# A change to a kernel

A Trainium2 kernel in Tile. Each change is traced through the code before it is run; then its result is given, and at the end why.

## The inputs

From the reference program:

~~~python
D_MODEL = 1024
BATCH = 1
SEQ = 256
DEPTH = 1
N_HEADS_DIL = 6
N_HEADS_MOBA = 6
N_HEADS_MEM = 4
N_HEADS_MIX = N_HEADS_DIL + N_HEADS_MOBA + N_HEADS_MEM
HEAD_DIM = D_MODEL // N_HEADS_MIX
W_DIL = N_HEADS_DIL * HEAD_DIM
W_MOBA = N_HEADS_MOBA * HEAD_DIM
W_MEM = N_HEADS_MEM * HEAD_DIM
MIX_WIDTH = W_DIL + W_MOBA + W_MEM
IN_WIDTH = 3 * W_DIL + 3 * W_MOBA + W_MEM
DIL_CONFIGS = ((128, 1), (512, 4), (2048, 16))
BAND_BLOCK = 128
MOBA_BLOCK = 256
MOBA_TOPK = 3
MOBA_QBLOCK = 128
MEM_LEN = 256
PEER_HEADS = 8
PEER_NKEYS = 128
PEER_EXPERTS = PEER_NKEYS * PEER_NKEYS
PEER_TOPK = 16
PEER_DKEY = 256
PEER_CHUNK = 128
RMS_EPS = 1e-6
NEG_INF = -1e30
DEPTH_2 = 2
CHUNK = 64
Q_BLOCK = 128
EPS = 1e-6
HEAD_DIM_2 = 64
FOX_HEADS = 8
FOX_W = FOX_HEADS * HEAD_DIM_2
SB_HEADS = 8
SB_W = SB_HEADS * HEAD_DIM_2
MLA_HEADS = 8
MLA_Q_RANK = 384
MLA_KV_RANK = 256
MLA_NOPE = 64
MLA_ROPE = 32
MLA_V = 64
MLA_W = MLA_HEADS * MLA_V
ROPE_BASE = 10000.0
N_BRANCH = 3
def setup_inputs(seed=0):
    out = dict(first_inputs(seed))
    for name, value in second_inputs(seed + 1).items():
        if name != "x":
            out[name + "_2"] = value
    return out
def setup_inputs(seed=0):
    import zlib
    import numpy as np
    out = dict(_drawn_inputs(seed))
    spreads = {}
    factors = {'qg_dil': 4.753,
     'kg_dil': 4.646,
     'qg_moba': 3.911,
     'kg_moba': 4.167,
     'qg_mem': 4.331,
     'kg_mem': 3.908,
     'g_memtok': 3.229,
     'og_dil': 3.725,
     'og_moba': 3.534,
     'og_mem': 4.26,
     'g_ffn': 2.944,
     'g_mix_2': 2.832,
     'b_ada_2': 5.403,
     'g_mla_q_2': 8.0,
     'w_mla_uq_2': 2.874,
     'g_mla_kv_2': 8.0}
    for name, (base, spread) in spreads.items():
        noise = np.random.default_rng([zlib.crc32(name.encode()), seed]).standard_normal(out[name].shape)
        drawn = base * np.exp(spread * noise) if base else spread * noise
        out[name] = jnp.asarray(drawn.astype(out[name].dtype))
    for name, factor in factors.items():
        out[name] = (out[name] * factor).astype(out[name].dtype)
    return out
~~~

## The kernel

This version passes the check below. Parts that the changes do not touch are left out, as marked.

~~~python
import math
from contextlib import ExitStack
import numpy as np
import concourse.bass as bass
import concourse.tile as tile
from concourse import mybir
from concourse._compat import with_exitstack
F32 = mybir.dt.float32
F32R = mybir.dt.float32r
I32 = mybir.dt.int32
U32 = mybir.dt.uint32
AF = mybir.ActivationFunctionType
OP = mybir.AluOpType
PSUM = bass.MemoryType.PSUM
P = 128
T = 256
D = 1024
DT = 8
EPS = 1e-6
BIG = -1.0e30
NEXP = 128
NTOP = 16
PH = 8
FF = 22
DEPTH_2 = 2
SPLIT = 96
NX = T + 2
NEARLY = 7
COLS = {}
def _col(name, n):
    COLS[name] = (sum(w for _, w in COLS.values()), n)
for _n, _w in (
    ("g_mix", 8), ("og", 8), ("g_ffn", 8), ("g_memtok", 8),
    ("qd", 1), ("kd", 1), ("qb", 1), ("kb", 1), ("qm", 1), ("km", 1),
    ("g_mix2_0", 8), ("g_mix2_1", 8), ("g_ffn2_0", 8), ("g_ffn2_1", 8),
    ("g_mq_0", 3), ("g_mq_1", 3), ("g_mkv_0", 2), ("g_mkv_1", 2),
# ... lines 37 to 40 left out
NCOLS = sum(w for _, w in COLS.values())
class Stream:
    def __init__(self, k, src, chunk=1024):
        self.k, self.src, self.chunk = k, src, chunk
        self.width = src.shape[0] // P
        self.cur = None
    def get(self, col, n):
        c = col // self.chunk
        if self.cur != c:
            lo = c * self.chunk
            w = min(self.chunk, self.width - lo)
            piece = self.src[lo * P:(lo + w) * P].rearrange("(p c) -> p c", p=P)
            self.h, self.l = self.k.load_split(piece, w)
            self.cur = c
        o = col - c * self.chunk
        return self.h[:, o:o + n], self.l[:, o:o + n]
class Rms:
    def __init__(self, k, width, ones, n, ss=None, pre=True):
        self.k, self.width, self.ones, self.n, self.i = k, width, ones, n, 0
        self.pre = pre and n > 2 and ones is not None
        self.ss = k.psN.tile([P, T], F32, tag="ss", name="ss") if ss is None else ss
    def add(self, ap):
        nc, tmp, i, n = self.k.nc, self.k.tmp, self.i, self.n
        self.i += 1
        if self.pre and i == 0:
            self.acc = tmp.tile([P, T], F32, tag="sa", name="sa", bufs=1)
            nc.scalar.activation(self.acc, ap, AF.Square)
            return
        sq = tmp.tile([P, T], F32, tag="sq", name="sq", bufs=2)
        nc.scalar.activation(sq, ap, AF.Square)
        if self.pre and i < n - 1:
            nc.gpsimd.tensor_tensor(self.acc, self.acc, sq, OP.add)
            return
        if self.pre:
            self.last = sq
        else:
            nc.tensor.matmul(self.ss, self.ones, sq, start=i == 0, stop=i == n - 1)
    def finish(self, tag="nr", rows=P):
        nc, tmp = self.k.nc, self.k.tmp
        if self.pre:
            nc.tensor.matmul(self.ss, self.ones, self.acc, start=True, stop=False)
            nc.tensor.matmul(self.ss, self.ones, self.last, start=False, stop=True)
        y = tmp.tile([P, T], F32, tag="ny", name="ny", bufs=2)
        a = tmp.tile([P, T], F32, tag="na", name="na", bufs=2)
        full = tmp.tile([P, T], F32, tag=tag, name="nr", bufs=2)
        ss, y, a, r = (t[:rows] for t in (self.ss, y, a, full))
        nc.scalar.activation(y, ss, AF.Ln, scale=1.0 / self.width, bias=self.k.eps[:rows])
        nc.scalar.activation(y, y, AF.Exp, scale=-0.5)
        nc.vector.scalar_tensor_tensor(a, ss, self.width * EPS, y, OP.add, OP.mult)
        nc.vector.scalar_tensor_tensor(a, a, -0.5 / self.width, y, OP.mult, OP.mult)
        nc.vector.scalar_tensor_tensor(r, a, 1.5, y, OP.add, OP.mult)
        return full
class Norm:
    def __init__(self, k, pool, x, a, sh=None, ss=None, pre=True):
        self.k, self.x, self.a, self.sh = k, x, a, sh
        nc = k.nc
        self.rms = Rms(k, D, k.ones, DT, ss, pre)
        self.xh = pool.tile([P, DT, NX], F32R, tag="xh", name="xh")
        self.xl = pool.tile([P, DT, NX], F32R, tag="xl", name="xl")
        self.n = T if sh is None else NX
        if sh is not None:
            wide = sh.unsqueeze(2).to_broadcast([P, DT, 2])
            nc.vector.tensor_copy(self.xh[:, :, T:NX], wide)
            nc.vector.tensor_tensor(self.xl[:, :, T:NX], wide, self.xh[:, :, T:NX].bitcast(F32), OP.subtract)
    def add(self, i):
        k, nc = self.k, self.k.nc
        x, a, h = self.x[:, i], self.a[:, i:i + 1], self.xh[:, i, 0:T]
        nc.scalar.activation(h, x, AF.Copy, scale=a)
        nc.vector.scalar_tensor_tensor(self.xl[:, i, 0:T], x, a, h.bitcast(F32), OP.mult, OP.subtract)
        self.rms.add(self.x[:, i])
    def finish(self):
        self.r = self.rms.finish("nrx")
    def early(self, s, m):
        k = self.k
        if m < 3:
            ps = k.psA.tile([P, 512], F32, tag="mt", name="mt")
        else:
            pool, tag = (k.psO, "po") if m == 3 else (k.psS, "s") if m < 6 else (k.psT, "tp")
            ps = pool.tile([P, 512], F32, tag=tag, name="mt")
        for i in range(DT):
            wh, wl = s.get((m * DT + i) * P, P)
            k.mm3(ps[:, :self.n], wh, wl, self.xh[:, i, :self.n], self.xl[:, i, :self.n], i == 0, i == DT - 1)
        return ps
    def head(self, s, n, at):
        out = []
        for m in range(n):
            if m == at:
                self.finish()
            out.append(self.early(s, m))
        return out
    def fix(self, ps, out):
        nc = self.k.nc
        nc.vector.tensor_tensor(out, ps[:, 0:T], self.r, OP.mult)
        if self.sh is not None:
            nc.vector.tensor_scalar(out, out, ps[:, T:T + 1], None, OP.add)
        return out
    def fixed(self, early, uh, ul):
        out = [self.k.tmp.tile([P, T], F32, tag="fx", name="fx", bufs=NEARLY) for _ in early]
        self.fix(early[0], out[0])
        self.full(uh, ul)
        for e, o in zip(early[1:], out[1:]):
            self.fix(e, o)
        return out
    def full(self, uh, ul):
        k, nc = self.k, self.k.nc
        for i in range(DT):
            u = k.tmp.tile([P, T], F32, tag="u", name="u", bufs=2)
            nc.vector.scalar_tensor_tensor(u, self.x[:, i], self.a[:, i:i + 1], self.r, OP.mult, OP.mult)
            if self.sh is None:
                last = k.split(uh[:, i], ul[:, i], u)
            else:
                b = self.sh[:, i:i + 1]
                nc.scalar.activation(uh[:, i], u, AF.Identity, bias=b)
                last = nc.vector.scalar_tensor_tensor(ul[:, i], u, b, uh[:, i].bitcast(F32), OP.add, OP.subtract)
        return last.ins
class Ada:
    def __init__(self, k, l, cond):
        self.k, self.l, self.cond, self.i, self.wait = k, l, cond, 0, None
    def step(self, w):
        k, i = self.k, self.i
        self.flush()
        if i == 48:
            return False
        t = w[i % len(w)]
        with k.tc.issue_after(k.last_load):
            k.nc.sync.dma_start(t, k.a[f"ada_{self.l}"][i * P:(i + 1) * P])
        self.wait, self.i = (t, i), i + 1
        return True
    def flush(self):
        k, nc, mod = self.k, self.k.nc, self.k.mod[self.l]
        if self.wait is None:
            return
        (t, i), self.wait = self.wait, None
        with k.tc.issue_after(k.last_low):
            nc.vector.scalar_tensor_tensor(t, t, 1.0, self.cond, OP.mult, OP.mult, accum_out=mod[:, i:i + 1])
        if i == 47:
            nc.vector.tensor_add(mod, mod, k.gains(f"b_ada_{self.l}"))
class Final:
    def __init__(self, k, pool):
        self.k = k
        self.rms = Rms(k, D, k.ones, DT)
        self.xa = pool.tile([P, DT, T], F32, name="xa")
    def add(self, i):
        k = self.k
        k.nc.vector.tensor_scalar(self.xa[:, i], k.X[:, i], k.col("g_final", i), None, OP.mult)
        self.rms.add(k.X[:, i])
    def finish(self):
        self.r = self.rms.finish()
class Kern:
    def __init__(self, tc, a, dbg=None):
        self.tc, self.nc, self.a, self.dbg = tc, tc.nc, a, dbg
    def pool(self, ctx, name, bufs=1, psum=False, side="left"):
        kw = dict(name=name, bufs=bufs, reuse_waits="tile", side=side)
        if psum:
            kw["space"] = PSUM
        return ctx.enter_context(self.tc.tile_pool(**kw))
    def load_split(self, src, w):
        nc = self.nc
        raw = self.wp.tile([P, 1024], F32, tag="raw", name="raw", bufs=4)
        self.last_load = nc.sync.dma_start(raw[:, :w], src).ins
        h = self.wp.tile([P, 1024], F32R, tag="wh", name="wh", bufs=3)
        nc.scalar.activation(h[:, :w], raw[:, :w], AF.Copy)
        l = self.wp.tile([P, 1024], F32R, tag="wl", name="wl", bufs=3)
        c = w * 3 // 4
        self.last_low = nc.vector.tensor_sub(l[:, :c], raw[:, :c], h[:, :c].bitcast(F32)).ins
        nc.gpsimd.tensor_tensor(l[:, c:w], raw[:, c:w], h[:, c:w].bitcast(F32), OP.subtract)
        return h, l
    def col(self, name, i=0, rows=slice(0, P)):
        o, _ = COLS[name]
        return self.cols[rows, o + i:o + i + 1]
    def mm3(self, out, wh, wl, xh, xl, start, stop):
        mm = self.nc.tensor.matmul
        mm(out, wh, xh, start=start, stop=False)
        mm(out, wh, xl, start=False, stop=False)
        mm(out, wl, xh, start=False, stop=stop)
    def mtile(self, s, m, nk, xh, xl, base=0):
        ps = self.psA.tile([P, T], F32, tag="mt", name="mt")
        for k in range(nk):
            wh, wl = s.get((base + m * nk + k) * P, P)
            self.mm3(ps, wh, wl, xh[:, k], xl[:, k], k == 0, k == nk - 1)
        return ps
    def vproj(self, s, nk, n, xh, xl, v, base=0):
        nc = self.nc
        ps = [self.psA.tile([P, 512], F32, tag="mt", name="vt") for _ in range(2)]
# ... lines 225 to 234 left out
    def split(self, h, l, src):
        nc = self.nc
        nc.scalar.activation(h, src, AF.Copy)
        return nc.vector.tensor_sub(l, src, h.bitcast(F32))
    def norm_split(self, xs, r, gain, hs, ls):
        nc = self.nc
        for i, x in enumerate(xs):
            u = self.tmp.tile([P, T], F32, tag="u", name="u", bufs=2)
            nc.vector.scalar_tensor_tensor(u, x, gain(i), r, OP.mult, OP.mult)
            self.split(hs[:, i], ls[:, i], u)
    def attn(self, q, k, v, vc, out, prow, bias, scale):
        nc = self.nc
        s = self.psS.tile([P, 512], F32, tag="s", name="s")
        p = self.tmp.tile([P, 512], F32, tag="p", name="p", bufs=3)
        st = self.tmp.tile([P, 4], F32, tag="st", name="st", bufs=3)
# ... lines 250 to 269 left out
        rd = self.tmp.tile([P, 2], F32, tag="rd", name="rd", bufs=3)
# ... lines 271 to 273 left out
        tp = self.psT.tile([P, 512], F32, tag="tp", name="tp")
        for j, (kb, qb) in enumerate(blk):
# ... lines 276 to 278 left out
        pt = self.tmp.tile([P, 512], F32, tag="pt", name="pt", bufs=2)
# ... lines 280 to 286 left out
    def dump(self, name, ap):
        if self.dbg is not None and name in self.a:
            self.nc.sync.dma_start(self.a[name], ap)
    def run(self):
        nc, a = self.nc, self.a
        with ExitStack() as ctx:
            st = self.pool(ctx, "st")
            self.X = st.tile([P, DT, T], F32, name="X")
            self.xv = a["x"].rearrange("p (n t) -> p n t", n=DT)
            self.cols = st.tile([P, NCOLS], F32, name="cols")
            nc.sync.dma_start(self.cols, a["cols"])
            nc.sync.dma_start(self.X[:, 0:2], self.xv[:, 0:2])
            self.ones = st.tile([P, P], F32, name="ones")
            nc.vector.memset(self.ones, 1.0)
            sq = st.tile([P, 2, P], F32, name="sqc")
            self.ident, self.iota = (sq[:, i] for i in range(2))
            self.sqc = sq
            self.mod = [st.tile([P, 48], F32, name=f"mod{l}") for l in range(DEPTH_2)]
            self.eps = st.tile([P, 1], F32, name="eps")
# ... lines 306 to 309 left out
            self.pre = self.pool(early, "pre", side="right").tile([P, 6, T], F32, name="pre")
# ... lines 311 to 315 left out
    def gains(self, name):
        o, n = COLS[name]
        return self.cols[:, o:o + n]
    def new_u(self, pool):
        self.uh = pool.tile([P, DT, T], F32R, tag="uh", name="uh")
        self.ul = pool.tile([P, DT, T], F32R, tag="ul", name="ul")
    def tables(self, name):
        return self.tc.keep_in_program_order(self.nc.scalar.preload_act_table_set(name)).ins
    def layer1_mix(self):
        nc, a = self.nc, self.a
        with ExitStack() as ctx:
# ... lines 327 to 330 left out
            self.psO = self.pool(ctx, "psO1", 1, True)
            self.tmp = self.pool(ctx, "tmp1")
            b = self.pool(ctx, "l1")
            X = self.X
            self.tables("natural_log_exp_and_others")
            s1 = Stream(self, a["w_in1"])
            s1.get(0, P)
            for i in range(1, 4):
                nc.sync.dma_start(X[:, 2 * i:2 * i + 2], self.xv[:, 2 * i:2 * i + 2])
# ... lines 340 to 342 left out
            nc.scalar.dma_start(self.sqc, a["sqc"].rearrange("p (n c) -> p n c", n=2))
            early = nx.head(s1, 6, 0)
            biasv = a["bias1"].rearrange("p (n c) -> p n c", n=12)
            mem = b.tile([P, DT, T], F32, name="mem")
            sel = b.tile([P, 6, 12], F32, name="sel")
            nc.scalar.dma_start(sel, a["sel"].rearrange("p (n c) -> p n c", n=6))
            selt = b.tile([12, 6, P], F32, name="selt")
            nc.scalar.dma_start(selt, a["selt"].rearrange("p (n c) -> p n c", n=6))
            mh = b.tile([P, DT, T], F32R, name="mh")
            ml = b.tile([P, DT, T], F32R, name="ml")
            self.new_u(self.up)
            uh, ul = self.uh, self.ul
            yh = b.tile([P, 8, T], F32R, name="yh")
            yl = b.tile([P, 8, T], F32R, name="yl")
            def project(tag, nh, qs, ks, vs, xh, xl, qn, kn, early=None):
                npair = nh // 2
                q = b.tile([P, npair, T], F32, tag="q" + tag, name="q")
                k = b.tile([P, npair, T], F32, tag="k" + tag, name="k")
                v = b.tile([P, 2, nh * 64], F32, tag="v" + tag, name="v")
                rows = 4 * npair
                heads = []
                def unit(src, dst, gain, copy=True):
                    sq = b.tile([P, T], F32, tag="hsq", name="hsq", bufs=6)
                    nc.scalar.activation(sq, src, AF.Square)
                    if copy:
                        nc.scalar.copy(dst, src)
                    heads.append((dst, gain, sq))
                if early:
                    for m in range(npair):
                        unit(nx.fix(early[m], q[:, m]), q[:, m], qn, False)
                    for m in range(npair):
                        unit(nx.fix(early[npair + m], k[:, m]), k[:, m], kn, False)
                    nx.full(uh, ul)
                else:
                    for m in range(npair):
                        unit(self.mtile(qs[0], m, DT, uh, ul, qs[1]), q[:, m], qn)
                    for m in range(npair):
                        unit(self.mtile(ks[0], m, DT, xh, xl, ks[1]), k[:, m], kn)
                hn = Rms(self, 64, None, 2 * npair)
                for i, (_, _, sq) in enumerate(heads):
                    nc.tensor.matmul(hn.ss[:rows], sel[:, i, :rows], sq, start=i == 0, stop=i == 2 * npair - 1)
                r = hn.finish("nr", rows)
                for i, (dst, gain, _) in enumerate(heads):
                    pb = self.psS.tile([P, T], F32, tag="s", name="pb")
                    nc.tensor.matmul(pb, selt[:rows, i], r[:rows], start=True, stop=True)
                    nc.vector.scalar_tensor_tensor(dst, dst, self.col(gain), pb, OP.mult, OP.mult)
                self.vproj(vs, DT, nh * 64, xh, xl, v)
                return q, k, v
            def attend(tag, nh, qkv, bias_of, y0):
                npair = nh // 2
                q, k, v = qkv
                o = b.tile([P, npair, T], F32, tag="o" + tag, name="o")
                for m in range(npair):
                    po = self.psO.tile([P, T], F32, tag="po", name="po")
                    for j in range(2):
                        h = 2 * m + j
                        rows = slice(64 * j, 64 * j + 64)
                        self.attn(q[rows, m], k[rows, m], v, slice(64 * h, 64 * h + 64), po, 64 * j,
                                  bias_of(h), 0.125)
                    nc.vector.tensor_copy(o[:, m], po)
                rn = Rms(self, 64 * nh, self.ones, npair)
                for m in range(npair):
                    rn.add(o[:, m])
                r = rn.finish()
                self.norm_split([o[:, m] for m in range(npair)], r, lambda i: self.col("og", y0 + i),
                                yh[:, y0:y0 + npair], yl[:, y0:y0 + npair])
            d = project("d", 6, (s1, 0), (s1, 24), Stream(self, a["w_vd"], 768), uh, ul, "qd", "kd", early)
            bias = [b.tile([P, 6, 3 * P], F32, tag="bias", name="bias")]
            nc.sync.dma_start(bias[0], biasv[:, 0:6])
            nc.sync.dma_start(mem, a["mem"].rearrange("p (n t) -> p n t", n=DT))
            rn = Rms(self, D, self.ones, DT)
            for i in range(DT):
                rn.add(mem[:, i])
            r = rn.finish()
            self.norm_split([mem[:, i] for i in range(DT)], r, lambda i: self.col("g_memtok", i), mh, ml)
            attend("d", 6, d, lambda h: bias[0][:, h], 0)
            bias.append(b.tile([P, 6, 3 * P], F32, tag="bias", name="bias"))
            nc.sync.dma_start(bias[1], biasv[:, 6:12])
            d = project("b", 6, (s1, 48), (s1, 72), Stream(self, a["w_vb"], 768), uh, ul, "qb", "kb")
            attend("b", 6, d, lambda h: bias[1][:, h], 3)
            d = project("m", 4, (s1, 96), (Stream(self, a["w_km"]), 0), Stream(self, a["w_vm"]), mh, ml, "qm", "km")
            so = Stream(self, a["w_out1"])
            nw = [0]
            def wout(out, k, start, stop):
                wh, wl = so.get(nw[0] * P, P)
                nw[0] += 1
                self.mm3(out, wh, wl, yh[:, k], yl[:, k], start, stop)
            attend("m", 4, d, lambda h: None, 6)
            acc = [self.psA.tile([P, 2, T], F32, tag="mt", name="wacc") for _ in range(3)]
            for k in range(6):
                for m in range(6):
                    wout(acc[m // 2][:, m % 2], k, k == 0 and m % 2 == 0, False)
            nx = Norm(self, b, X, self.gains("g_ffn"))
            for m in range(DT):
                if m < 6:
                    ps = acc[m // 2][:, m % 2]
                    for k in (6, 7):
                        wout(ps, k, False, k == 7 and m % 2 == 1)
                    if m % 2 == 0:
                        continue
                    done = ((m - 1, acc[m // 2][:, 0]), (m, ps))
                else:
                    ps = self.psA.tile([P, T], F32, tag="mt", name="mt")
# ... lines 446 to 459 left out
    def topk16(self, src, n, vals, idx, scratch):
        nc = self.nc
        nc.vector.max(vals[:, 0:8], src)
        nc.vector.max_index(idx[:, 0:8], vals[:, 0:8], src)
        nc.vector.match_replace(scratch, vals[:, 0:8], src, -3.0e38)
        nc.vector.max(vals[:, 8:16], scratch)
        nc.vector.max_index(idx[:, 8:16], vals[:, 8:16], scratch)
    def route(self, tk, tabs, psG):
        nc, a = self.nc, self.a
        i1t, i2t, gt = tabs
        V = [[tk.tile([P, PH, NTOP], F32, name=f"V{s}{t}") for t in range(2)] for s in range(2)]
        I = [[tk.tile([P, PH, NTOP], U32, name=f"I{s}{t}") for t in range(2)] for s in range(2)]
        TV = [tk.tile([P, PH, NTOP], F32, name=f"TV{t}") for t in range(2)]
        TP = [tk.tile([P, PH, NTOP], U32, name=f"TP{t}") for t in range(2)]
        io16 = self.iota[:, 0:NTOP]
        for h in range(PH):
            for s in range(2):
                if 2 * h + s < 6:
                    q = self.pre[:, 2 * h + s]
                else:
                    ps = self.mtile(self.sq, 2 * h + s, DT, self.uh, self.ul)
                    q = tk.tile([P, T], F32, tag="pq", name="pq", bufs=2)
                    nc.scalar.copy(q, ps)
                sub = tk.tile([P, P], F32, tag="sub", name="sub", bufs=2)
                nc.sync.dma_start(sub, a["sub"][:, (2 * h + s) * P:(2 * h + s + 1) * P])
                sc = psG.tile([P, 2, P], F32, tag="g", name="sc")
                for t in range(2):
                    nc.tensor.matmul(sc[:, t], q[:, t * P:t * P + P], sub, start=True, stop=True)
                ss = tk.tile([P, 2, P], F32, tag="ss", name="ssc", bufs=2)
                nc.scalar.copy(ss, sc)
                for t in range(2):
                    s2 = tk.tile([P, P], F32, tag="s2", name="s2", bufs=2)
# ... lines 492 to 494 left out
            for t in range(2):
                cand = tk.tile([P, NTOP, NTOP], F32, tag="cand", name="cand", bufs=2)
                nc.vector.tensor_tensor(cand, V[0][t][:, h].unsqueeze(2).to_broadcast([P, NTOP, NTOP]),
                                        V[1][t][:, h].unsqueeze(1).to_broadcast([P, NTOP, NTOP]), OP.add)
                c2 = tk.tile([P, NTOP * NTOP], F32, tag="c2", name="c2", bufs=1)
                self.topk16(cand.rearrange("p a b -> p (a b)"), NTOP * NTOP, TV[t][:, h], TP[t][:, h], c2)
                yield
        NP = PH * NTOP
        for t in range(2):
            gat = []
            for s in range(2):
                rk = tk.tile([P, NP], U32, tag="rk", name="rk", bufs=1)
                flat = TP[t].rearrange("p a b -> p (a b)")
                if s == 0:
                    nc.vector.tensor_scalar(rk, flat, 4, None, OP.logical_shift_right)
                else:
                    nc.vector.tensor_scalar(rk, flat, 15, None, OP.bitwise_and)
                rf = tk.tile([P, NP], F32, tag="rf", name="rf", bufs=1)
                nc.vector.tensor_copy(rf, rk)
                xf = tk.tile([P, PH, NTOP], F32, tag="xf", name="xf", bufs=1)
                nc.vector.tensor_copy(xf, I[s][t])
                gi = tk.tile([P, NP], F32, tag=f"gi{s}", name="gi", bufs=1)
                for h2 in range(4):
                    eq = tk.tile([P, 2, NTOP, NTOP], F32, tag="eq", name="eq", bufs=1)
                    ef = eq.rearrange("p h a b -> p (h a) b")
                    nc.vector.tensor_tensor(ef, rf[:, h2 * 32:h2 * 32 + 32].unsqueeze(2).to_broadcast([P, 32, NTOP]),
                                            io16.unsqueeze(1).to_broadcast([P, 32, NTOP]), OP.is_equal)
                    nc.gpsimd.tensor_tensor(eq, eq, xf[:, 2 * h2:2 * h2 + 2].unsqueeze(2)
                                            .to_broadcast([P, 2, NTOP, NTOP]), OP.mult)
                    nc.vector.reduce_sum(gi[:, h2 * 32:h2 * 32 + 32], ef, axis=mybir.AxisListType.X)
                    yield
                gat.append(gi)
            g = tk.tile([P, PH, NTOP], F32, tag="gg", name="gg", bufs=1)
            nc.vector.tensor_tensor(g, TV[t], TV[t][:, :, 0:1].to_broadcast([P, PH, NTOP]), OP.subtract)
            nc.scalar.activation(g, g, AF.Exp)
            den = tk.tile([P, PH], F32, tag="gd", name="gd", bufs=1)
            nc.vector.reduce_sum(den, g, axis=mybir.AxisListType.X)
            nc.vector.reciprocal(den, den)
            nc.vector.tensor_tensor(g, g, den.unsqueeze(2).to_broadcast([P, PH, NTOP]), OP.mult)
            ps = psG.tile([P, 3, P], F32, tag="g", name="tpg")
            for j, src in enumerate((gat[0], gat[1], g.rearrange("p a b -> p (a b)"))):
                nc.tensor.transpose(ps[:, j], src, self.ident)
            for j, dst in enumerate(tabs):
                nc.vector.tensor_copy(dst[:, t * P:t * P + P], ps[:, j])
            yield
    def peer(self, outer, early):
        nc, a = self.nc, self.a
        X = self.X
        with ExitStack() as pctx:
            psV = self.pool(pctx, "psV", 1, True)
            self.psA = self.pool(pctx, "psA2", 2, True)
            psG = self.pool(pctx, "psG", 2, True)
            ctx = ExitStack()
            pgA = self.pool(ctx, "gA")
            gA = pgA.tile([P, SPLIT, T], F32, name="gA")
            scr = self.pool(ctx, "scr")
            tabs = [scr.tile([P, T], F32, name=f"tab{i}") for i in range(3)]
            i1t, i2t, gt = tabs
            su = Stream(self, a["pu"])
            gB = None
            def gcols(i2):
                return gA[:, i2] if i2 < SPLIT else gB[:, i2 - SPLIT]
            def unit(i2, done):
                ps = self.mtile(su, i2, DT, self.uh, self.ul)
                g = gcols(i2)
                if done < T:
                    nc.scalar.activation(g[:, done:], ps[:, done:], AF.Gelu)
                if done:
                    t = scr.tile([P, T], F32, tag="gt", name="gtmp", bufs=2)
                    nc.scalar.activation(t[:, :done], ps[:, :done], AF.Gelu)
                    nc.vector.tensor_tensor(g[:, :done], g[:, :done], t[:, :done], OP.mult)
            def group(t0, m):
                ps = psG.tile([P, 4, NEXP], F32, tag="g", name="gps")
                for j in range(4):
                    t = t0 + j
                    xy = scr.tile([P, 2, P], F32, tag="xy", name="xy", bufs=7)
                    nc.vector.tensor_scalar(xy[:, 0], self.iota, i1t[:, t:t + 1], gt[:, t:t + 1], OP.is_equal, OP.mult)
                    (nc.gpsimd if t % 8 < 5 else nc.vector).tensor_scalar(
                        xy[:, 1], self.iota, i2t[:, t:t + 1], None, OP.is_equal)
                    nc.tensor.matmul(ps[:, j], xy[:, 0], xy[:, 1], start=True, stop=True)
                pv = ps.rearrange("p t i -> p i t")
                for base, gx, n in ((0, gA, SPLIT), (SPLIT, gB, NEXP - SPLIT)):
                    c = min(max(m - base, 0), n)
                    o = gx[:, :, t0:t0 + 4]
                    if c:
                        nc.vector.tensor_tensor(o[:, :c], o[:, :c], pv[:, base:base + c], OP.mult)
                    if c < n:
                        nc.scalar.copy(o[:, c:], pv[:, base + c:base + n])
            i2 = 0
            with ExitStack() as c2:
                tk = self.pool(c2, "tk")
                for _ in self.route(tk, tabs, psG):
                    if i2 < SPLIT:
# ... lines 588 to 590 left out
            pgB = self.pool(ctx, "gB")
            gB = pgB.tile([P, NEXP - SPLIT, T], F32, name="gB")
            rest = NEXP - i2
            for j in range(64):
                group(4 * j, i2)
                while i2 < NEXP - 4 and (NEXP - 4 - i2) * 64 > (rest - 4) * (63 - j):
                    unit(i2, 4 * j + 4)
                    i2 += 1
# ... lines 599 to 601 left out
            cond = self.up.tile([P, 2, D], F32, tag="uh", name="cond1")
            adw = self.up.tile([P, 2, D], F32, tag="ul", name="adaw")
# ... lines 604 to 606 left out
            def silu():
                self.tables("natural_log_exp_and_others")
                nc.scalar.activation(e, cond[:, 0], AF.Exp, scale=-1.0)
                nc.vector.tensor_scalar(e, e, 1.0, None, OP.add)
                nc.vector.reciprocal(e, e)
                nc.vector.tensor_tensor(cond[:, 0], cond[:, 0], e, OP.mult)
            def warm():
                self.tables("trig_and_small")
                self.rope_tables(cond[:, 1, 0:T], cond[:, 1, T:2 * T],
                                 lambda dt: scr.tile([P, T], dt, tag="xy", name="rp", bufs=7))
            ad, adw = Ada(self, 0, cond[:, 0]), [adw[:, 0], adw[:, 1]]
            acc = [psV.tile([P, 2, T], F32, name=f"acc{i}") for i in range(4)]
            sv = Stream(self, a["pv"])
            last = NEXP - 2
            def wsplit(i2):
                wh = scr.tile([P, T], F32R, tag="xy", name="vwh", bufs=7)
                wl = scr.tile([P, T], F32R, tag="xy", name="vwl", bufs=7)
                self.split(wh, wl, gcols(i2))
                vh, vl = sv.get(i2 * D, D)
                return vh, vl, wh, wl
            def vmm(m, i2, vh, vl, wh, wl):
                c = slice(m * P, m * P + P)
                self.mm3(acc[m // 2][:, m % 2], vh[:, c], vl[:, c], wh, wl, i2 == 0 and m % 2 == 0,
                         i2 == NEXP - 1 and m % 2 == 1)
# ... lines 631 to 652 left out
            nx = self.mod_norm("g_mix2_0", 0, 0, 1, psG.tile([P, T], F32, tag="g", name="ss"))
# ... lines 654 to 683 left out
    def mod_norm(self, gname, l, sh, sc, ss=None):
        A = self.tmp.tile([P, DT], F32, tag="A", name="A", bufs=2)
        mod = self.mod[l]
        self.nc.vector.scalar_tensor_tensor(A, mod[:, sc * 8:sc * 8 + 8], 1.0, self.gains(gname), OP.add, OP.mult)
        return Norm(self, self.u2, self.X, A, mod[:, sh * 8:sh * 8 + 8], ss)
    def second(self, ctx, nx):
# ... lines 690 to 692 left out
        self.psS = self.pool(ctx, "psS3", 2, True)
# ... lines 694 to 696 left out
        rope = c2.tile([P, 2, T], F32, name="rope")
        nc.gpsimd.tensor_copy(rope, self.cond[:, 1, 0:2 * T].rearrange("p (n t) -> p n t", n=2))
        self.cosT, self.sinT = rope[:, 0], rope[:, 1]
        cond = c2.tile([P, D], F32, name="cond2")
        nc.gpsimd.tensor_copy(cond, self.cond[:, 0])
        self.ad = Ada(self, 1, cond)
        self.mask = c2.tile([P, 2, 3 * P], F32, name="mask2")
        nc.scalar.dma_start(self.mask, a["mask2"].rearrange("p (n c) -> p n c", n=2))
        self.tri = c2.tile([P, 2, P], F32, name="tri")
# ... lines 706 to 713 left out
    def tick(self, l):
        if l == 0:
            self.ad.step(self.adw)
    def heads64(self, ps, dst, m, scale=None):
        nc = self.nc
        for j in range(2):
            nc.scalar.copy(dst[0:64, 2 * m + j], ps[64 * j:64 * j + 64])
    def block_attn(self, ctx, l, nx, c2):
        nc, a, X = self.nc, self.a, self.X
        tmp = self.tmp
# ... lines 724 to 726 left out
        uh, ul = self.uh, self.ul
# ... lines 728 to 730 left out
        def mt():
            m = nm[0]
            nm[0] += 1
            return fixed[m] if m < NEARLY else self.mtile(s, m, DT, uh, ul)
        yh = b.tile([P, 12, T], F32R, name="yh2")
        yl = b.tile([P, 12, T], F32R, name="yl2")
        gates = b.tile([P, 24, T], F32, name="gates")
        ps = mt()
        f = slice(32, 40)
        kr = tmp.tile([P, 2, T], F32, tag="p", name="kr", bufs=3)
        nc.vector.tensor_tensor(kr[64:96, 0], ps[0:32], self.cosT[0:32], OP.mult)
        nc.vector.tensor_tensor(kr[64:96, 1], ps[64:96], self.sinT[64:96], OP.mult)
        y = tmp.tile([P, T], F32, tag="na", name="fy", bufs=2)
        nc.vector.tensor_scalar(y[f], ps[f], self.col(f"b_fox_{l}", 0, f), -1.0, OP.add, OP.mult)
        e = tmp.tile([P, T], F32, tag="ny", name="fe", bufs=2)
# ... lines 746 to 749 left out
        on = tmp.tile([P, T], F32, tag="nv", name="fo", bufs=2)
        nc.gpsimd.memset(on[f], 1.0)
        cs = tmp.tile([P, T], F32, tag="sq", name="cs", bufs=2)
        nc.vector.tensor_tensor_scan(cs[f], on[f], y[f], 0.0, OP.mult, OP.add)
        nc.vector.tensor_scalar(cs[f], cs[f], 8.0, None, OP.mult)
        qa = self.u2.tile([P, 8, T], F32, tag="xh", name="qa")
        ka = self.u2.tile([P, 8, T], F32, tag="xl", name="ka")
        va = b.tile([P, 2, 512], F32, tag="va", name="va")
# ... lines 758 to 764 left out
        def heads(q, k, v, rows, bias, scale, y0):
            for m in range(4):
                po = self.psO.tile([P, T], F32, tag="po", name="po")
                for j in range(2):
                    h = 2 * m + j
                    self.attn(q[rows, h], k[rows, h], v, slice(64 * h, 64 * h + 64), po, 64 * j, bias, scale)
                self.split(yh[:, y0 + m], yl[:, y0 + m], po)
        heads(qa, ka, va, slice(0, 65), self.mask[:, 0], 0.125, 0)
        sq = b.tile([P, 4, T], F32, tag="sq2", name="sq2")
        sk = b.tile([P, 4, T], F32, tag="sk2", name="sk2")
        sv = b.tile([P, 2, 512], F32, name="sv2")
# ... lines 776 to 780 left out
        for m in range(4):
            po = self.psO.tile([P, T], F32, tag="po", name="po")
# ... lines 783 to 787 left out
        lat = b.tile([P, 5, T], F32, name="lat")
        lh = b.tile([P, 5, T], F32R, name="lh")
        ll = b.tile([P, 5, T], F32R, name="ll")
# ... lines 791 to 798 left out
        qm = self.u2.tile([P, 8, T], F32, tag="xh", name="qm")
        km = self.u2.tile([P, 8, T], F32, tag="xl", name="km")
        vm = b.tile([P, 2, 512], F32, tag="va", name="vm")
# ... lines 802 to 804 left out
        for m in range(2):
            t = tmp.tile([P, 2, T], F32, tag="p", name="rt", bufs=3)
# ... lines 807 to 818 left out
        if l == 0:
            self.adw = [b.tile([P, D], F32, tag=t, name="adaw") for t in ("sq2", "sk2")]
# ... lines 821 to 826 left out
        mh, ml = self.uh, self.ul
# ... lines 828 to 842 left out
        return self.residual(a[f"w_out2_{l}"], DT, mh, ml, l, 2, self.mod_norm(f"g_ffn2_{l}", l, 3, 4))
    def residual(self, src, nk, xh, xl, l, gt, nx):
        nc, X = self.nc, self.X
        s = Stream(self, src)
        for m in range(DT):
            ps = self.mtile(s, m, nk, xh, xl)
            nc.vector.scalar_tensor_tensor(X[:, m], ps, self.mod[l][:, gt * 8 + m:gt * 8 + m + 1], X[:, m],
                                           OP.mult, OP.add)
            nx.add(m)
        return nx
    def stick(self, q, k, v, vc, out, prow):
        nc, tmp = self.nc, self.tmp
        W = 3 * P
        z = self.psS.tile([P, 512], F32, tag="s", name="z")
        nc.tensor.matmul(z[:, 0:T], k[:, 0:P], q, start=True, stop=False)
        nc.tensor.matmul(z[:, T:W], k[:, P:T], q[:, P:T], start=False, stop=True)
        e = tmp.tile([P, 512], F32, tag="p", name="se", bufs=3)
# ... lines 860 to 869 left out
        p = tmp.tile([P, 512], F32, tag="pt", name="sp", bufs=2)
# ... lines 871 to 877 left out
    def block_ffn(self, ctx, l, nx):
        nc, a, X = self.nc, self.a, self.X
        b = self.pool(ctx, f"f{l}")
        hh = b.tile([P, FF, T], F32R, name="hh")
        hl = b.tile([P, FF, T], F32R, name="hl")
        s = Stream(self, a[f"w_gu_{l}"])
        if l == 0:
            self.adw = [b.tile([P, D], F32, name=f"adaw{i}") for i in range(2)]
# ... lines 886 to 888 left out
        def mt(m):
            return fixed[m] if m < NEARLY else self.mtile(s, m, DT, self.uh, self.ul)
        for m in range(FF):
            pg = mt(2 * m)
            sg = self.tmp.tile([P, T], F32, tag="na", name="sg", bufs=2)
# ... lines 894 to 909 left out
def _tiles(w):
    k, m = w.shape
    return np.ascontiguousarray(w.reshape(k // P, P, m // P, P).transpose(1, 2, 0, 3)).reshape(P, -1)
def _rows(w):
    k, n = w.shape
    return np.ascontiguousarray(w.reshape(k // P, P, n).transpose(1, 0, 2)).reshape(P, -1)
def _pieces(w, chunk=1024):
    return np.concatenate([w[:, lo:lo + chunk].ravel() for lo in range(0, w.shape[1], chunk)])
def _vec(v):
    return np.ascontiguousarray(v.reshape(-1, P).T)
def _layout(i):
# ... lines 921 to 924 left out
    qd, kd, vd, qb, kb, vb, qm = np.split(w, [384, 768, 1152, 1536, 1920, 2304], axis=1)
    f["w_in1"] = _tiles(np.concatenate([qd, kd, qb, kb, qm], axis=1))
    f["w_vd"], f["w_vb"] = _rows(vd), _rows(vb)
    km, vm = np.split(i["w_mem_kv"][0], 2, axis=1)
    f["w_km"], f["w_vm"] = _tiles(km), _rows(vm)
# ... lines 930 to 976 left out
    def put(name, arr):
        o, n = COLS[name]
        cols[:, o:o + n] = arr
# ... lines 980 to 983 left out
    for n, s in (("qd", "qg_dil"), ("kd", "kg_dil"), ("qb", "qg_moba"), ("kb", "kg_moba"), ("qm", "qg_mem"),
                 ("km", "kg_mem")):
        put(n, _vec(np.tile(i[s][0], 2)))
# ... lines 987 to 992 left out
        o, _ = COLS[f"b_fox_{l}"]
# ... lines 994 to 1005 left out
    iota = np.tile(lane.astype(np.float32), (P, 1))
# ... lines 1007 to 1009 left out
    def causal3(m):
        return np.concatenate([m[:P, :P], m[P:, :]], axis=1).astype(np.float32)
# ... lines 1012 to 1014 left out
    bias = [causal3(np.where(count > 0, 8.0 * (logc - np.float32(s) * delta), 8.0 * BIG)) for s in slopes[0::2]]
# ... lines 1016 to 1022 left out
def build(nc, shapes, extra=()):
    aps = {n: nc.dram_tensor("in_" + n, s, mybir.dt.from_np(d), kind="ExternalInput").ap() for n, s, d in shapes}
    aps["out"] = nc.dram_tensor("out_0_dram", (P, DT * T), F32, kind="ExternalOutput").ap()
    for n in extra:
        aps[n] = nc.dram_tensor(n, (P, DT, T), F32, kind="ExternalOutput").ap()
    with tile.TileContext(nc, schedule_with_timeline_sim=True) as tc:
        Kern(tc, aps, dbg=extra or None).run()
def kernel(**inputs):
    import concourse.bacc as bacc
    from concourse.bass_utils import run_bass_kernel_spmd
    f = {n: np.ascontiguousarray(v) for n, v in _layout({n: np.asarray(v) for n, v in inputs.items()}).items()}
    nc = bacc.Bacc("TRN2", target_bir_lowering=False, num_devices=1)
    build(nc, [(n, v.shape, v.dtype) for n, v in f.items()])
    r = run_bass_kernel_spmd(nc, [{"in_" + n: v for n, v in f.items()}], core_ids=[0])
    y = r.results[0]["out_0_dram"].reshape(P, DT, T)
    return np.ascontiguousarray(y.transpose(2, 1, 0)).reshape(1, T, D)
~~~

## The check

Each version is built for the chip and then run in the instruction-level simulator with its race detector on. The run must end, and the outputs must be finite and agree with the reference within bounds. A version can fail by a data race, a semaphore race, a deadlock, NaN or inf, wrong values, a read of memory that it has not written, or a refusal by the build. The simulator fills memory that was never written with NaN and refuses most reads of bytes that still belong to an earlier tile. Tile gives a tile its slot at its first write; tiles of one tag take their slots in the order in which the code first writes them, while other ready work may be reordered; a deadlock over slots is found when the kernel is built.

## Change 1, to the kernel above

~~~diff
--- before.py
+++ after.py
@@ -7,6 +7,7 @@
 from concourse._compat import with_exitstack
 F32 = mybir.dt.float32
 F32R = mybir.dt.float32r
+F16 = mybir.dt.float16
 I32 = mybir.dt.int32
 U32 = mybir.dt.uint32
 AF = mybir.ActivationFunctionType
@@ -26,6 +27,7 @@
 SPLIT = 96
 NX = T + 2
 NEARLY = 7
+GSCALE = 1024.0
 COLS = {}
 def _col(name, n):
     COLS[name] = (sum(w for _, w in COLS.values()), n)
@@ -201,7 +203,7 @@
         h = self.wp.tile([P, 1024], F32R, tag="wh", name="wh", bufs=3)
         nc.scalar.activation(h[:, :w], raw[:, :w], AF.Copy)
         l = self.wp.tile([P, 1024], F32R, tag="wl", name="wl", bufs=3)
-        c = w * 3 // 4
+        c = w - w // self.share
         self.last_low = nc.vector.tensor_sub(l[:, :c], raw[:, :c], h[:, :c].bitcast(F32)).ins
         nc.gpsimd.tensor_tensor(l[:, c:w], raw[:, c:w], h[:, c:w].bitcast(F32), OP.subtract)
         return h, l
@@ -298,9 +300,9 @@
             nc.sync.dma_start(self.X[:, 0:2], self.xv[:, 0:2])
             self.ones = st.tile([P, P], F32, name="ones")
             nc.vector.memset(self.ones, 1.0)
-            sq = st.tile([P, 2, P], F32, name="sqc")
-            self.ident, self.iota = (sq[:, i] for i in range(2))
-            self.sqc = sq
+            self.ident = st.tile([P, P], F32, name="ident")
+            self.share = 4
+            self.iota = st.tile([P, P], F16, name="iota")
             self.mod = [st.tile([P, 48], F32, name=f"mod{l}") for l in range(DEPTH_2)]
             self.eps = st.tile([P, 1], F32, name="eps")
             nc.vector.memset(self.eps, EPS)
@@ -340,7 +342,11 @@
             nx = Norm(self, b, X, self.gains("g_mix"), pre=False)
             for i in range(DT):
                 nx.add(i)
-            nc.scalar.dma_start(self.sqc, a["sqc"].rearrange("p (n c) -> p n c", n=2))
+            sqc = a["sqc"].rearrange("p (n c) -> p n c", n=2)
+            nc.scalar.dma_start(self.ident, sqc[:, 0])
+            iota = self.tmp.tile([P, P], F32, tag="u", name="iota", bufs=2)
+            nc.scalar.dma_start(iota, sqc[:, 1])
+            nc.vector.tensor_copy(self.iota, iota)
             early = nx.head(s1, 6, 0)
             biasv = a["bias1"].rearrange("p (n c) -> p n c", n=12)
             mem = b.tile([P, DT, T], F32, name="mem")
@@ -410,24 +416,24 @@
             bias = [b.tile([P, 6, 3 * P], F32, tag="bias", name="bias")]
             nc.sync.dma_start(bias[0], biasv[:, 0:6])
             nc.sync.dma_start(mem, a["mem"].rearrange("p (n t) -> p n t", n=DT))
+            db = project("b", 6, (s1, 48), (s1, 72), Stream(self, a["w_vb"], 768), uh, ul, "qb", "kb")
             rn = Rms(self, D, self.ones, DT)
             for i in range(DT):
                 rn.add(mem[:, i])
             r = rn.finish()
             self.norm_split([mem[:, i] for i in range(DT)], r, lambda i: self.col("g_memtok", i), mh, ml)
             attend("d", 6, d, lambda h: bias[0][:, h], 0)
+            dm = project("m", 4, (s1, 96), (Stream(self, a["w_km"]), 0), Stream(self, a["w_vm"]), mh, ml, "qm", "km")
             bias.append(b.tile([P, 6, 3 * P], F32, tag="bias", name="bias"))
             nc.sync.dma_start(bias[1], biasv[:, 6:12])
-            d = project("b", 6, (s1, 48), (s1, 72), Stream(self, a["w_vb"], 768), uh, ul, "qb", "kb")
-            attend("b", 6, d, lambda h: bias[1][:, h], 3)
-            d = project("m", 4, (s1, 96), (Stream(self, a["w_km"]), 0), Stream(self, a["w_vm"]), mh, ml, "qm", "km")
+            attend("b", 6, db, lambda h: bias[1][:, h], 3)
+            attend("m", 4, dm, lambda h: None, 6)
             so = Stream(self, a["w_out1"])
             nw = [0]
             def wout(out, k, start, stop):
                 wh, wl = so.get(nw[0] * P, P)
                 nw[0] += 1
                 self.mm3(out, wh, wl, yh[:, k], yl[:, k], start, stop)
-            attend("m", 4, d, lambda h: None, 6)
             acc = [self.psA.tile([P, 2, T], F32, tag="mt", name="wacc") for _ in range(3)]
             for k in range(6):
                 for m in range(6):
@@ -466,7 +472,7 @@
         nc.vector.max_index(idx[:, 8:16], vals[:, 8:16], scratch)
     def route(self, tk, tabs, psG):
         nc, a = self.nc, self.a
-        i1t, i2t, gt = tabs
+        i1t, i2t, gt, g2t = tabs
         V = [[tk.tile([P, PH, NTOP], F32, name=f"V{s}{t}") for t in range(2)] for s in range(2)]
         I = [[tk.tile([P, PH, NTOP], U32, name=f"I{s}{t}") for t in range(2)] for s in range(2)]
         TV = [tk.tile([P, PH, NTOP], F32, name=f"TV{t}") for t in range(2)]
@@ -503,19 +509,19 @@
         for t in range(2):
             gat = []
             for s in range(2):
-                rk = tk.tile([P, NP], U32, tag="rk", name="rk", bufs=1)
+                rk = tk.tile([P, NP], U32, tag="rk", name="rk", bufs=2)
                 flat = TP[t].rearrange("p a b -> p (a b)")
                 if s == 0:
                     nc.vector.tensor_scalar(rk, flat, 4, None, OP.logical_shift_right)
                 else:
                     nc.vector.tensor_scalar(rk, flat, 15, None, OP.bitwise_and)
-                rf = tk.tile([P, NP], F32, tag="rf", name="rf", bufs=1)
+                rf = tk.tile([P, NP], F32, tag="rf", name="rf", bufs=2)
                 nc.vector.tensor_copy(rf, rk)
-                xf = tk.tile([P, PH, NTOP], F32, tag="xf", name="xf", bufs=1)
+                xf = tk.tile([P, PH, NTOP], F32, tag="xf", name="xf", bufs=2)
                 nc.vector.tensor_copy(xf, I[s][t])
-                gi = tk.tile([P, NP], F32, tag=f"gi{s}", name="gi", bufs=1)
+                gi = tk.tile([P, NP], F32, tag=f"gi{s}", name="gi", bufs=2)
                 for h2 in range(4):
-                    eq = tk.tile([P, 2, NTOP, NTOP], F32, tag="eq", name="eq", bufs=1)
+                    eq = tk.tile([P, 2, NTOP, NTOP], F32, tag="eq", name="eq", bufs=2)
                     ef = eq.rearrange("p h a b -> p (h a) b")
                     nc.vector.tensor_tensor(ef, rf[:, h2 * 32:h2 * 32 + 32].unsqueeze(2).to_broadcast([P, 32, NTOP]),
                                             io16.unsqueeze(1).to_broadcast([P, 32, NTOP]), OP.is_equal)
@@ -534,8 +540,13 @@
             ps = psG.tile([P, 3, P], F32, tag="g", name="tpg")
             for j, src in enumerate((gat[0], gat[1], g.rearrange("p a b -> p (a b)"))):
                 nc.tensor.transpose(ps[:, j], src, self.ident)
-            for j, dst in enumerate(tabs):
-                nc.vector.tensor_copy(dst[:, t * P:t * P + P], ps[:, j])
+            c = slice(t * P, t * P + P)
+            nc.vector.tensor_copy(i1t[:, c], ps[:, 0])
+            nc.vector.tensor_copy(i2t[:, c], ps[:, 1])
+            nc.vector.tensor_scalar(gt[:, c], ps[:, 2], GSCALE, None, OP.mult)
+            half = tk.tile([P, P], F16, tag="gh", name="gh", bufs=1)
+            nc.vector.tensor_copy(half, gt[:, c])
+            nc.vector.tensor_tensor(g2t[:, c], gt[:, c], half, OP.subtract)
             yield
     def peer(self, outer, early):
         nc, a = self.nc, self.a
@@ -548,8 +559,8 @@
             pgA = self.pool(ctx, "gA")
             gA = pgA.tile([P, SPLIT, T], F32, name="gA")
             scr = self.pool(ctx, "scr")
-            tabs = [scr.tile([P, T], F32, name=f"tab{i}") for i in range(3)]
-            i1t, i2t, gt = tabs
+            tabs = [scr.tile([P, T], F32, name=f"tab{i}") for i in range(4)]
+            i1t, i2t, gt, g2t = tabs
             su = Stream(self, a["pu"])
             gB = None
             def gcols(i2):
@@ -563,42 +574,56 @@
                     t = scr.tile([P, T], F32, tag="gt", name="gtmp", bufs=2)
                     nc.scalar.activation(t[:, :done], ps[:, :done], AF.Gelu)
                     nc.vector.tensor_tensor(g[:, :done], g[:, :done], t[:, :done], OP.mult)
-            def group(t0, m):
+            def group(t0, m, by_act):
                 ps = psG.tile([P, 4, NEXP], F32, tag="g", name="gps")
+                iota, tok = self.iota, []
                 for j in range(4):
                     t = t0 + j
-                    xy = scr.tile([P, 2, P], F32, tag="xy", name="xy", bufs=7)
-                    nc.vector.tensor_scalar(xy[:, 0], self.iota, i1t[:, t:t + 1], gt[:, t:t + 1], OP.is_equal, OP.mult)
-                    (nc.gpsimd if t % 8 < 5 else nc.vector).tensor_scalar(
-                        xy[:, 1], self.iota, i2t[:, t:t + 1], None, OP.is_equal)
-                    nc.tensor.matmul(ps[:, j], xy[:, 0], xy[:, 1], start=True, stop=True)
+                    i1, i2, g, g2 = (tab[:, t:t + 1] for tab in tabs)
+                    xy = scr.tile([P, 4, P], F16, tag="xy", name="xy", bufs=7)
+                    if by_act:
+                        nc.vector.tensor_scalar(xy[:, 3], iota, i1, None, OP.is_equal)
+                        nc.scalar.activation(xy[:, 0], xy[:, 3], AF.Copy, scale=g)
+                        nc.scalar.activation(xy[:, 1], xy[:, 3], AF.Copy, scale=g2)
+                    else:
+                        nc.vector.tensor_scalar(xy[:, 0], iota, i1, g, OP.is_equal, OP.mult)
+                        nc.vector.tensor_scalar(xy[:, 1], iota, i1, g2, OP.is_equal, OP.mult)
+                    (nc.gpsimd if t % 8 < 6 else nc.vector).tensor_scalar(xy[:, 2], iota, i2, None, OP.is_equal)
+                    tok.append(xy)
+                for j, xy in enumerate(tok):
+                    for i in range(2):
+                        nc.tensor.matmul(ps[:, j], xy[:, i], xy[:, 2], start=j + i == 0, stop=j + i == 4)
                 pv = ps.rearrange("p t i -> p i t")
                 for base, gx, n in ((0, gA, SPLIT), (SPLIT, gB, NEXP - SPLIT)):
                     c = min(max(m - base, 0), n)
                     o = gx[:, :, t0:t0 + 4]
                     if c:
-                        nc.vector.tensor_tensor(o[:, :c], o[:, :c], pv[:, base:base + c], OP.mult)
+                        nc.vector.scalar_tensor_tensor(o[:, :c], pv[:, base:base + c], 1.0 / GSCALE, o[:, :c],
+                                                       OP.mult, OP.mult)
                     if c < n:
-                        nc.scalar.copy(o[:, c:], pv[:, base + c:base + n])
+                        nc.scalar.activation(o[:, c:], pv[:, base + c:base + n], AF.Copy, scale=1.0 / GSCALE)
             i2 = 0
             with ExitStack() as c2:
                 tk = self.pool(c2, "tk")
-                for _ in self.route(tk, tabs, psG):
-                    if i2 < SPLIT:
+                self.share = 3
+                for step, _ in enumerate(self.route(tk, tabs, psG)):
+                    if i2 < SPLIT and step % 4 < 3:
                         unit(i2, 0)
                         i2 += 1
             early.close()
+            self.share = 4
             pgB = self.pool(ctx, "gB")
             gB = pgB.tile([P, NEXP - SPLIT, T], F32, name="gB")
             rest = NEXP - i2
             for j in range(64):
-                group(4 * j, i2)
+                group(4 * j, i2, j % 2 == 0)
                 while i2 < NEXP - 4 and (NEXP - 4 - i2) * 64 > (rest - 4) * (63 - j):
                     unit(i2, 4 * j + 4)
                     i2 += 1
             while i2 < NEXP:
                 unit(i2, T)
                 i2 += 1
+            self.share = 4
             cond = self.up.tile([P, 2, D], F32, tag="uh", name="cond1")
             adw = self.up.tile([P, 2, D], F32, tag="ul", name="adaw")
             e = adw[:, 0]
~~~

### Trace

1. Hunks in order.
   - `F16` and `GSCALE = 1024.0` are added.
   - `load_split`: `c = w - w // self.share`.
   - `run`: `sqc` [P,2,128] F32 becomes `ident` F32 and `iota` F16, and `self.share = 4`.
   - `layer1_mix`: two DMAs replace one, with an F32 staging tile in tag `u` and a copy to F16.
   - `project("b")` moves ahead of the mem norm, `project("m")` ahead of `bias[1]`, and `attend("m")` ahead of `so`.
   - `route`: a fourth table `g2t`; `rk`, `rf`, `xf`, `gi*`, `eq` go to bufs=2; `gt` is scaled; a `gh` tile is added.
   - `peer`: four tabs. `group` builds four F16 planes and two matmuls per token in one PSUM bank, unscales on evacuation, and may use ScalarE. Units run on three of four route steps, and `share` changes to 3 and back.

2. `load_split`. Is `share` set before the first load? `self.share = 4` sits beside `ident` in `run`; the first printed load is `s1.get(0, P)` in `layer1_mix`. That method allocates from pools and uses `X` made in `run`; its call is on a left-out line. With share 4, w=1024 gives c=768 and w=768 gives 576, equal to `w * 3 // 4`. With share 3, 1024 − 341 = 683; VectorE writes 0:683 and GpSimd 683:1024, disjoint and complete. All are 4-byte elements, so an odd start is aligned.

3. `iota`. The DMA `nc.scalar.dma_start(iota, sqc[:, 1])` writes all 128 columns of the staging tile, then `tensor_copy(self.iota, iota)` reads it; Tile orders the pair. Tag `u` already holds [P,T] F32, so [P,P] fits. The next writer of `u` is `nx.full` in `project("d")`; with two slots nothing blocks. Lanes 0..127 are exact in fp16. `ident` is filled by its own DMA. Printed readers of `self.iota` are `io16` and `group`. Left-out lines could also read it; nothing is assumed of them. No printed line still uses `self.sqc`.

4. Moved projections: can a slot be taken while still needed? `"q" + tag`, `"k" + tag` and `"v" + tag` differ for d, b, m, so `qd` survives `project("b")`. `hsq` has six slots; project d uses 6, b 6, m 4, each set read by its own `sel` matmuls before the next. `nr` is consumed inside each project.
   - Stream `s1`: `head` ends at column 6143, chunk 5. Project b starts at 48·128 = 6144, chunk 6, and ends at 12287, chunk 11. Project m starts at 12288, chunk 12. Each starts on a fresh load, so the `w_vd` and `w_vb` loads that rotate `wh`/`wl` leave no stale handle in use.
   - `project("m")` reads `mh`, `ml`; the `norm_split` that writes them still precedes it.

5. `bias`: one slot. `bias[1]` is first written by the DMA after `attend("d")`, whose lambda reads `bias[0]`. Its slot waits only on those reads, and `project("m")` between them does not use it. `attend("b")` takes `db` and `bias[1]`; `attend("m")` takes `dm`. y0 is 0, 3, 6, so all eight `yh` blocks are written before `wout` reads them. No cycle appears.

6. `route`. `gt` gets 1024·g from PSUM, one PSUM input. `half` rounds `gt` to fp16, and `gt - half` goes to `g2t` in F32. Gates lie in (0,1], so at most 1024, far below fp16 overflow. Does the high plane match `half`? `is_equal` times g gives g or 0 and rounds to fp16 on write, the same value rounded the same way; the low plane adds the residual, leaving about 22 bits. Mixed F16/F32 inputs are legal: the Trainium skill on VectorE says compute is fp32 internally. Each t writes columns t·128..t·128+127 of all four tabs; t=0,1 cover 256.

7. `group` PSUM. `ps` is 4·128·4 = 2048 bytes, one bank. `start=j + i == 0` is true only at (0,0); `stop=j + i == 4` only at (3,1), since j≤3 and i≤1. Trip (0,0) clears the bank's bits and writes columns 0–127; (0,1) adds; (1,0) finds bits clear and overwrites 128–255; (1,1) adds; (3,1) ends. The PSUM page of the Trainium skill gives this idiom for disjoint columns: `first_mm` on the first matmul in the bank only. One bank's TensorE writes keep queue order under Tile.

8. `group` SBUF. `xy` is 4·128·2 = 1024 bytes, equal to the F32R [P,256] users of the tag. On even j plane 3 is written, then read by two Copy activations with pointer scales, a form `Norm.add` uses. On odd j plane 3 is neither written nor read. Plane 2 is always written, by GpSimd for t%8 of 0..5 and VectorE for 6, 7; both touch only SBUF. Could holding four tiles before the matmuls deadlock on seven slots? Group 0 takes 0–3, group 1 takes 4–6 and then waits for slot 0, freed by group 0's matmuls, which need only group 0's planes and a `psG` bank. That closes it.

9. Evacuation. `scalar_tensor_tensor(o, pv, 1/1024, o, mult, mult)` has one PSUM input and one SBUF input, two free dims. ScalarE's Copy with scale 1/1024 covers the rest. For a middle trip j=30, with m=i2, columns below m hold gelu and are multiplied; those above get the gate. A later `unit(i2, 4j+4)` finds columns 0..4j+3 written by groups and writes the rest itself. At j=63 the loop condition is `(124 - i2)*64 > 0`, so i2 reaches 124, and the tail runs four with done=T. Fewer units in the route only make `rest` larger.

10. Space. In the gB phase: gA 98304, gB 32768, printed scr (4 tabs 4096, gt 2048, xy 7168) 13312, uh+ul 16384, wp (4+3+3)·4096 = 40960; together 201728. Printed st without cols: X 8192, ones 512, ident 512, iota 256, mod 384, eps 4 = 9860. That is 211588, against about 208 KiB, leaving about 1,200 for cols, padding and unseen tiles. The printed column widths come to 86+ and lines 37–40 are left out, so the sum cannot be finished. Growth here is +1024 for the tab and −256 in st, 768 in all. In the route phase tk sums to about 25376 with `pre` 6144, 1248 under gB's 32768; it is smaller. PSUM stays 4+2+2 = 8 banks.

11. Weighing. No printed line gives a certain fault. The riskiest new access is the bank shared by eight matmuls with one `start`, closed by `start=j + i == 0` and the bit rule. The residual doubt is the tight SBUF total in the gB phase, which would appear as a build refusal. The forecast is that the version passes.

Verdict before the run: it passes the check (chance of passing: 84 in 100).

### Result

The version passed the check.

## Why change 1 passed

A near version deadlocked:

~~~text
DeadlockException: Deadlock detected!
Tile bias_1153 (needed by I-1154, InstDMACopy from kernel.py::421) is waiting for a slot of tag 'bias' (without tag= or offset=, a tile's tag is its name) of pool 'l1' (bufs=1); all of that tag's slots are held by bias_525.
Tile s_1201 (needed by I-1204, InstMatmult from kernel.py::252) is waiting for a slot of tag 's' (without tag= or offset=, a tile's tag is its name) of pool 'psS1' (bufs=2); all of that tag's slots are held by s_1157, s_1178.
[cut]
~~~

From that version to this one (the hunks that bear on the fault; 13 others are left out):

~~~diff
--- before.py
+++ after.py
@@ -379,5 +385,5 @@
                     for m in range(npair):
                         unit(self.mtile(ks[0], m, DT, xh, xl, ks[1]), k[:, m], kn)
-                hn = Rms(self, 64, None, 2 * npair, self.psS.tile([P, T], F32, tag="s", name="ss"))
+                hn = Rms(self, 64, None, 2 * npair)
                 for i, (_, _, sq) in enumerate(heads):
                     nc.tensor.matmul(hn.ss[:rows], sel[:, i, :rows], sq, start=i == 0, stop=i == 2 * npair - 1)
@@ -417,9 +423,9 @@
             r = rn.finish()
             self.norm_split([mem[:, i] for i in range(DT)], r, lambda i: self.col("g_memtok", i), mh, ml)
+            attend("d", 6, d, lambda h: bias[0][:, h], 0)
             dm = project("m", 4, (s1, 96), (Stream(self, a["w_km"]), 0), Stream(self, a["w_vm"]), mh, ml, "qm", "km")
             bias.append(b.tile([P, 6, 3 * P], F32, tag="bias", name="bias"))
             nc.sync.dma_start(bias[1], biasv[:, 6:12])
             attend("b", 6, db, lambda h: bias[1][:, h], 3)
-            attend("d", 6, d, lambda h: bias[0][:, h], 0)
             attend("m", 4, dm, lambda h: None, 6)
             so = Stream(self, a["w_out1"])
~~~

The fragile place is tag `bias`, which `b.tile([P, 6, 3 * P], F32, tag="bias", name="bias")` declares with no `bufs`. The message reports `(bufs=1)`, so `bias[1]` gets a slot only when every reader of `bias[0]` is done. Those readers are in `attend("d", 6, d, lambda h: bias[0][:, h], 0)`. In the passing version that call comes before `nc.sync.dma_start(bias[1], biasv[:, 6:12])` and `attend("b", 6, db, ...)`. No reader of `bias[0]` then waits on anything that needs `bias[1]`.

The near version put `attend("d", ...)` after `attend("b", ...)`. Its message says `bias_1153` waits while `bias_525` holds the only slot. Tiles of one tag are first written in code order, so the score tiles of `attend("b")` precede those of `attend("d")`. The two held slots, `s_1157` and `s_1178`, are likely tiles of `attend("b")` that cannot finish without `bias[1]`, and `s_1201` waits behind them. That closes the ring: bias slot, reads in `attend("d")`, `s` slots, `attend("b")`, bias slot.

The near version also placed `hn`'s sum in tag `s`. That is not needed for this ring, and the effect of that line alone is not run. The deciding rule, slot at first write in code order within a tag, is stated with the check; the message confirms the waits.

On a chip. No chip run of this version is shown, and a pass in the simulator leaves that open.

The trace in hindsight. Step 5 decided it: `bias[1]` "is first written by the DMA after `attend("d")`", and its slot "waits only on those reads". This is the order the near version lacked.

Step 10 has one false count: "The printed column widths come to 86+". The printed entries give 32 + 6 + 32 + 6 + 4 = 80, with lines left out. Its other sums recount correctly: 211588 bytes, about 1,200 left, 25376 for `tk`, and 8 PSUM banks.

The tight SBUF sum rested on left-out lines; the pass settles that the build finds space. It also settles, for the simulator only, the shared-bank `start=j + i == 0` sequence.

To carry over. When attention or projection calls are reordered around a single-slot tag, check that every reader of the old tile precedes, in code order, the first consumer of the new tile, counting the other tags whose slots those consumers hold.
